# A change to a kernel

A Trainium2 kernel in raw Bass. Each change is traced through the code before it is run; then its result is given, and at the end why.

## The inputs

From the reference program:

~~~python
D_MODEL = 1024
BATCH = 1
SEQ = 128
DEPTH = 2
DEC_BATCH = 1
DEC_SEQ = 256
PAST_LEN = 128
GRID_W = 64
D_CONV = 512
CONV_K = 31
N_HEADS = 8
QK_NOPE = 64
QK_ROPE = 32
QK_DIM = QK_NOPE + QK_ROPE
V_DIM = 64
Q_LORA = 256
KV_LORA = 128
N_GROUPS = 4
EXPERTS_PER_GROUP = 4
N_EXPERTS = N_GROUPS * EXPERTS_PER_GROUP
TOP_K_IN_GROUP = 2
D_EXPERT = 256
ROPE_BASE = 10000.0
Q_BLOCK = 128
EPS = 1e-6
IN_W = 2 * D_CONV + Q_LORA + KV_LORA + QK_ROPE + 2 * D_MODEL
kernel_name = 'hybrid_conv_mla_hmoe_diffusion_step'
~~~

The reference program's inputs, by name, type and shape:

~~~text
x_prompt: float32 [1, 128, 1024]
x_sample: float32 [1, 256, 1024]
cache_ckv: float32 [1, 2, 128, 128]
cache_krope: float32 [1, 2, 128, 32]
c: float32 [1, 1024]
c_ctx: float32 [1024]
w_ada: float32 [2, 1024, 6144]
b_ada: float32 [2, 6144]
norm1: float32 [2, 1024]
w_in: float32 [2, 1024, 3488]
q_lora_norm: float32 [2, 256]
w_uq: float32 [2, 256, 768]
kv_lora_norm: float32 [2, 128]
w_ukv: float32 [2, 128, 1024]
q_norm: float32 [2, 96]
k_norm: float32 [2, 96]
w_o: float32 [2, 512, 1024]
conv_dw: float32 [2, 31, 512]
conv_dw_b: float32 [2, 512]
conv_ln_g: float32 [2, 512]
conv_ln_b: float32 [2, 512]
w_pw2: float32 [2, 512, 1024]
w_out: float32 [2, 1024, 1024]
norm2: float32 [2, 1024]
w_group: float32 [2, 1024, 4]
b_group: float32 [2, 4]
w_expert: float32 [2, 1024, 16]
b_expert: float32 [2, 16]
w1: float32 [2, 16, 1024, 256]
w3: float32 [2, 16, 1024, 256]
w2: float32 [2, 16, 256, 1024]
~~~

## The kernel

This version passes the check below. Parts that the changes do not touch are left out, as marked.

~~~python
from contextlib import ExitStack
import numpy as np
import concourse.bass as bass
from concourse import mybir
F32 = mybir.dt.float32
I32 = mybir.dt.int32
F32R = mybir.dt.float32r
ALU = mybir.AluOpType
ACT = mybir.ActivationFunctionType
AX_X = mybir.AxisListType.X
P = 128
LAYERS = 2
D = 1024
KD = D // P
# ... lines 15 to 20 left out
DC = 512
# ... lines 22 to 28 left out
LAT_W = QL + KVL + ROPE
SMALL = 296
GROUPS, EPG = 4, 4
# ... lines 32 to 51 left out
def pre_stream(l):
# ... lines 53 to 65 left out
        for c in range(KC):
            out += [("glu", c), next(ada)]
        out += [("uq", 0), ("ukv", 0)]
    for c in range(KD):
        out += [("gate", c)] + [next(ada) for _ in range(GATE_ADAS[l][c])]
    nxt = iter(range(ADA_FIRST))
    for name in ("wo", "pw2"):
        for c in range(2):
            out += [(name, c), ("next", next(nxt))]
    for c in range(4):
        out.append(("wout", c))
        out += [("next", next(nxt)) for _ in range(NEXT_WOUT[c])]
    assert not list(nxt)
    return out
PRE = [[e for e in pre_stream(l) if l < LAYERS - 1 or e[0] != "next"] for l in range(LAYERS)]
PRE_AT = [{e: n for n, e in enumerate(units)} for units in PRE]
PRE_UNITS = [len(units) for units in PRE]
PRE_BASE = [sum(PRE_UNITS[:l]) for l in range(LAYERS + 1)]
PAIR = 2
PAIRS = GROUPS // PAIR
PAIR_EXPERTS = PAIR * EPG
PAIR_UNITS = 3 * PAIR_EXPERTS
SPLIT = [e for e in PRE[0] if e[0] in ("lat", "glu", "gate", "wo", "pw2", "wout")]
SPLIT_AT = {e: n for n, e in enumerate(SPLIT)}
PRE_SPLITS = len(SPLIT)
EARLY_SPLITS = SPLIT_AT[("wo", 0)]
MOE_PLACES = 4
def place_of(n):
    if SPLIT_AT[("gate", 0)] <= n < EARLY_SPLITS:
        return (n - SPLIT_AT[("gate", 0)]) % 2
    return (n - EARLY_SPLITS + 2) % 3 if n >= EARLY_SPLITS else n % 3
def pair_stream():
    out = [("up", 0, 0), ("up", 0, 1)]
    for e in range(PAIR_EXPERTS - 1):
        out += [("up", e + 1, 0), ("up", e + 1, 1), ("down", e, 0)]
    return out + [("down", PAIR_EXPERTS - 1, 0)]
STREAM = pair_stream()
STREAM_AT = {e: n for n, e in enumerate(STREAM)}
_FIELDS = [("b_ada", 48), ("norm1", KD), ("norm2", KD), ("dw", KC * TAPS), ("dw_b", KC), ("ln_g", KC),
           ("ln_b", KC), ("q_lora", QL // P), ("kv_lora", 1), ("q_norm", QK), ("k_norm", QK),
           ("route_b", GROUPS + EXPERTS), ("route_w", KD * (GROUPS + EXPERTS)),
           ("cache_ckv", PAST), ("cache_kr", ROPE)]
FIELD = {}
NPAR = 0
for _n, _w in _FIELDS:
    FIELD[_n] = (NPAR, NPAR + _w)
    NPAR += _w
NR = GROUPS + EXPERTS
C_ID, C_ONE, C_TRI, C_SLOT, C_FOLD, C_ROPE, C_ORD, C_ADA = 0, 128, 256, 384, 512, 544, 544 + 64, 544 + 68
NCONST = C_ADA + 16
CONV_DIAG = 2 * KD - 3
CONV_PARTS = KD
QUAD = 32
QUADS = P // QUAD
CONV_GLU = [0, 8, 8, 10]
CONV_GATES = [12, 6, 6, 6, 6, 6, 6, 9]
BACK_BANKS = (2, 3, 6, 7, 0, 1, 4, 5)
# ... lines 123 to 129 stand in the diff
            out += [("sum", 0), ("sum", 1)]
        out += [("split", 3 * e + 5), ("turn", e)]
        if e == 2:
            out.append(("places", 0))
        out.append(("split", 3 * e + 6))
    out += [("gate", PAIR_EXPERTS - 1), ("split", PAIR_UNITS + 1), ("turn", PAIR_EXPERTS - 1)]
    out += [("gather", 0), ("gather", 1), ("split", PAIR_UNITS + 2), ("sum", 2), ("sum", 3), ("gather", 2),
            ("gather", 3), ("weights", 0)]
    return [(kind, n) for kind, n in out
            if not last or kind not in ("gather", "weights") and not (kind == "split" and n >= PAIR_UNITS)]
def adas_after(l, kind, c):
    n = PRE_AT[l][(kind, c)] + 1
    out = []
    while n < PRE_UNITS[l] and PRE[l][n][0] in ("ada", "next"):
        out.append(PRE[l][n])
        n += 1
    return out
LATT_AFTER = 2
HROW_EARLY = 5
SHIFT_ROWS = 32
SCORES = H * TT
TURN_LAG = 4
WEIGH_LAG = 6
STEPS = SCORES + WEIGH_LAG
PROBS = 7
TURNED = 4
SCORE_BANKS = (0, 1, 2)
TURN_BANKS = (3, 4, ADA_BANK)
WO_AHEAD = {SCORES: 0, SCORES + 2: 1, SCORES + 4: 2, STEPS - 1: 3}
def score_of(i):
    p, t, a = i // (2 * TT), i % (2 * TT) // 2, i % 2
    return 2 * p + a, t
def attention_steps():
    out = []
    for i in range(STEPS):
        if i < SCORES:
            out.append(("scores", i))
        if 0 <= i - TURN_LAG < SCORES:
            out.append(("turn", i - TURN_LAG))
        n = i - WEIGH_LAG
        if n >= 0 and n % 2:
            out.append(("weigh", n // 2))
        if i in WO_AHEAD:
            out.append(("wo", WO_AHEAD[i]))
    return out
def pre_jobs():
    jobs = []
    def add(name, index, taker, bank=None):
        if bank is None:
            bank = add.next
            add.next = (add.next + 1) % add.banks
        jobs.append((name, index, bank, taker))
    add.next, add.banks = 0, ADA_BANK
    add("ss", 0, "act")
    for t in range(TT):
        add("lat", t, "dve", 4 + t)
    for c in range(KC):
        add("glu_a", c, "dve")
# ... lines 188 to 199 left out
    for c in range(KD):
        add("gate", 2 * c, "act")
        add("gate", 2 * c + 1, "act")
# ... lines 203 to 208 left out
    for kind, n in attention_steps():
        if kind == "scores":
            add("s", n, "act", SCORE_BANKS[n % 3])
        elif kind == "turn":
# ... lines 213 to 215 left out
    add.next, add.banks = 0, ADA_BANK
# ... lines 217 to 244 left out
def build(nc, wpre, wmoe, x0, cond, par_in, const_in, x_out, ckv_out, kr_out):
    ctx = ExitStack()
    with ctx:
# ... lines 248 to 281 left out
        exo = v3(place("exo", TT * 5, at=rs_at + 4 * TT * P), TT)
# ... lines 283 to 287 left out
        eps = place("eps", 2)
        counts = place("counts", 2 * LAYERS + 1, I32)
        rounds, before = counts[0:1, 0:LAYERS], counts[0:1, LAYERS:2 * LAYERS + 1]
# ... lines 291 to 384 left out
        ex = v3(sm(TT * 5), TT)
# ... lines 386 to 403 left out
        rms = rt(TT)
# ... lines 405 to 410 left out
        ps = ctx.enter_context(nc.psum_tensor("ps", [P, 8, 512], F32))
# ... lines 412 to 441 left out
        split_used = sem("split_used")
# ... lines 443 to 484 left out
        ex_in = sem("ex_in")
        ex_out = sem("ex_out")
# ... lines 487 to 502 left out
        x_moe = sem("x_moe")
# ... lines 504 to 508 left out
        def value_of(eng, e):
            return e if isinstance(e, int) else eng.snap(e)
# ... lines 511 to 518 left out
        def rounds_before(eng, l):
# ... lines 520 to 522 left out
            return eng.value_load(before[0:1, l:l + 1], min_val=0, max_val=3 * PAIRS * LAYERS)
# ... lines 524 to 558 left out
        def _(sp):
# ... lines 560 to 563 left out
            for l in range(LAYERS):
# ... lines 565 to 589 left out
                for pair in range(1, PAIRS):
# ... lines 591 to 593 left out
                with sp.If(n > 1):
                    with sp.Fori(1, n) as p:
                        with sp.Fori(0, PAIRS) as pair:
                            experts(done + p * PAIRS + pair, pair)
# ... lines 598 to 600 left out
            for c in range(0, KD, 2):
                sp.wait_ge(x_moe, total * KD + (c + 2))
# ... lines 603 to 629 left out
        def _(pe):
# ... lines 631 to 678 left out
            for l in range(LAYERS):
# ... lines 680 to 694 left out
                def split_unit(kind, c, chunks, width=None):
# ... lines 696 to 698 left out
                    hi, lo = (v3(a[place_of(n)][:, 0:used], chunks) for a in (w_hi, w_lo))
                    return lambda a, b: [(hi[:, d, a:b], lo[:, d, a:b]) for d in range(chunks)]
                def pairs(hi, lo, chunks, a, b):
                    return [(hi[:, d, a:b], lo[:, d, a:b]) for d in range(chunks)]
# ... lines 703 to 709 left out
                def ada(entry):
# ... lines 711 to 713 left out
                    if n == first_unit:
# ... lines 715 to 717 left out
                        else:
                            pe.wait_ge(x_moe, done * KD + (BACK_BANKS.index(ADA_BANK) + 1))
# ... lines 720 to 807 left out
                for c in range(KD):
                    w = split_unit("gate", c, KD)
                    for half in range(2):
                        out = begin("gate", 2 * c + half)
                        split_product(out[:, 0:TOK], w(half * P, (half + 1) * P), tokens).then_inc(psum_full, 1)
                    held.append(split_used)
                    for e in adas_after(l, "gate", c):
# ... lines 815 to 858 left out
                def wo_ahead(c):
                    n = SPLIT_AT[("wo", 0)]
                    hi, lo = (v3(a[place_of(n)], 4) for a in (w_hi, w_lo))
# ... lines 862 to 865 left out
                    split_product(begin("wo", c)[:, 0:TOK], [(hi[:, d, a:b], lo[:, d, a:b]) for d in range(3)],
                                  pairs(oT_hi, oT_lo, 3, 0, TOK), stop=False)
                for kind, n in attention_steps():
                    {"scores": scores, "turn": turn_probs, "weigh": weigh, "wo": wo_ahead}[kind](n)
                n = SPLIT_AT[("wo", 0)]
                hi, lo = (v3(a[place_of(n)], 4)[:, 3, :] for a in (w_hi, w_lo))
                wait_taken(pe, l, "oT", 3)
                for c in range(4):
                    a, b = c * P, (c + 1) * P
                    split_product(ps_of("wo", c)[:, 0:TOK], [(hi[:, a:b], lo[:, a:b])], pairs(oT_hi, oT_lo, 4, 0, TOK)[3:],
# ... lines 876 to 967 left out
                n = passes(pe, l)
                wait_taken(pe, l, "rank")
                wait_taken(pe, l, "srow")
                if l < LAYERS - 1:
                    pe.wait_ge(adaT_taken, batches_before(l, "next") + 1)
                settle(pe)
                def gather_weights(i):
                    n = EPG + 1
                    for b in range(PAIR):
                        m = product(ps[:, 7, FE + b * n:FE + (b + 1) * n], [pick[:, t, b * P:(b + 1) * P].bitcast(F32) for t in range(TT)],
                                    [cwr[:, t, :] for t in range(TT)])
                    m.then_inc(cwg_full, 1)
                def place_sums(i):
                    pe.wait_ge(pick_ready, i * PAIR + PAIR)
                    for t in range(TT):
                        m = mm(ps[:, 3, 0:PAIR * P], rms_rows[:, t, :], pick[:, t, :], start=(t == 0), stop=(t == TT - 1))
                        if t == 0:
                            first(m)
                    m.then_inc(ind_full, 1)
                def gather(i, quarter):
                    if quarter >= 2:
                        pe.wait_ge(hg_dve, i * QUARTERS + (quarter - 1))
                    for c in range(2):
                        out = ps[:, 4 + quarter % 2, c * PAIR * P:(c + 1) * PAIR * P]
                        f = 2 * quarter + c
                        for t in range(TT):
                            for part, src in enumerate((hrow_hi, hrow_lo)):
                                mm(out, src[:, t, f * P:(f + 1) * P], pick[:, t, :],
                                   start=(c + t + part == 0), stop=False)
                    if quarter == 0:
                        pe.wait_ge(ind_taken, i + 1)
                    for c in range(2):
                        out = ps[:, 4 + quarter % 2, c * PAIR * P:(c + 1) * PAIR * P]
                        rows = slice(QUAD * quarter, QUAD * (quarter + 1))
                        m = mm(out, srow[rows, c, :], places_sum[rows, :], start=False, stop=(c == 1))
                    m.then_inc(hg_full, 1)
                def pair_round(i, leads, last):
                    mbase = pe.snap(splits_before(pe, l, i) + PRE_SPLITS)
                    nxt = pe.snap(i + 1)
                    ex0 = pe.snap(i * PAIR_EXPERTS)
                    def up(e, half):
                        m = STREAM_AT[("up", e, half)]
                        at = e // EPG * P
                        wait_made(pe, mbase, m)
                        if e == 0:
                            pe.wait_ge(hg_dve, i * QUARTERS + (2 * half + 2))
                        if half == 0:
                            if e < 2:
                                pe.wait_ge(x_moe, i * KD + (BACK_BANKS.index(2 + e) + 1))
                            else:
                                pe.wait_ge(hm_ready, ex0 + (e - 1))
                        hi, lo = v3(w_hi[m % MOE_PLACES], 4), v3(w_lo[m % MOE_PLACES], 4)
                        m = split_product(
                            ps[:, 2 + e % 2, :], [(hg_hi[:, 4 * half + d, at:at + P], hg_lo[:, 4 * half + d, at:at + P])
                                                   for d in range(4)],
                            [(hi[:, d, :], lo[:, d, :]) for d in range(4)], start=(half == 0), stop=(half == 1))
                        if half == 1:
                            m.then_inc(hid_full, 1)
# ... lines 1026 to 1033 stand in the diff
                                   ).then_inc(hT_full, 1)
                    def down(e):
                        m = STREAM_AT[("down", e, 0)]
                        wait_made(pe, mbase, m)
                        pe.wait_ge(hT_taken, ex0 + (e + 1))
                        if e == EPG:
                            pe.wait_ge(y_dve, i * (2 * PAIR) + 2)
                        hi, lo = v3(w_hi[m % MOE_PLACES], 2), v3(w_lo[m % MOE_PLACES], 2)
                        for half in range(2):
                            a, b = half * 512, (half + 1) * 512
                            m = split_product(
                                ps[:, half, :], [(hT_hi[:, e % 2, c, :], hT_lo[e % 2][:, c, :]) for c in range(2)],
                                [(hi[:, c, a:b], lo[:, c, a:b]) for c in range(2)],
                                start=(e % EPG == 0), stop=(e % EPG == EPG - 1))
                        m.then_inc(w2_done, 1)
                        held.append(split_used)
                    def back(c, b):
                        if b == 1 and c in (0, KD // 2):
                            pe.wait_ge(y_dve, i * (2 * PAIR) + (2 + c // (KD // 2) + 1))
                        out = ps[:, BACK_BANKS[c], 0:TOK]
                        first(mm(out, y_hi[b][:, c * P:(c + 1) * P], pickT[b], start=(b == 0), stop=False))
                        m = mm(out, y_lo[b][:, c * P:(c + 1) * P], pickT[b], start=False, stop=(b == PAIR - 1))
                        if b == PAIR - 1:
                            m.then_inc(back_full, 1)
                    up(0, 0)
                    up(0, 1)
                    if leads:
                        pe.wait_ge(cw_ready, pe.snap(i + PAIRS))
                        gather_weights(i)
# ... lines 1063 to 1073 stand in the diff
                            pe.wait_ge(pickT_taken, i * PAIR + PAIR)
                            place_sums(nxt)
                            gather(nxt, 0)
                            gather(nxt, 1)
                        down(e)
                    if not last:
                        gather(nxt, 2)
                        gather(nxt, 3)
                        gather_weights(nxt)
                    pe.wait_ge(pickT_taken, i * PAIR + PAIR)
                    for c in range(BACK_EARLY):
                        back(c, 0)
                    for c in range(BACK_EARLY):
                        back(c, 1)
                    for c in range(BACK_EARLY, KD):
                        bank = BACK_BANKS[c]
                        if not last and bank in (7, 4, 5):
                            if bank == 7:
                                pe.wait_ge(cwg_taken, nxt + 1)
                            else:
                                pe.wait_ge(hg_dve, nxt * QUARTERS + (bank - 1))
                        if c == KD // 2:
                            pe.wait_ge(y_dve, i * (2 * PAIR) + 2 * PAIR)
                        back(c, 0)
                        back(c, 1)
                    assert not held
                with pe.Fori(0, n) as p:
                    i0 = pe.snap(done + p * PAIRS)
                    pe.wait_ge(x_moe, i0 * KD + KD)
                    place_sums(i0)
                    for quarter in range(QUARTERS):
                        gather(i0, quarter)
                    for pair in range(PAIRS):
                        pair_round(pe.snap(i0 + pair) if pair else i0, pair == 0, pair == PAIRS - 1)
        @block.scalar
        def _(act):
            af = nc.scalar.activation
            count = [0]
            def chain(ins):
                count[0] += 1
                ins.then_inc(act_order, 1)
                act.wait_ge(act_order, count[0])
            def rewind():
                if count[0]:
                    act.sem_clear(act_order)
                    count[0] = 0
            act.wait_ge(loaded, 32)
            af(cond_sb[:, :, :], cond_sb[:, :, :], ACT.Silu).then_inc(cond_ready, 1)
            act.wait_ge(set_up, 1)
            for l in range(LAYERS):
                done = rounds_before(act, l)
                base = splits_before(act, l, done)
                base16 = landed16(act, done)
                act.wait_ge(x_loaded, 16)
                def hi(n):
                    make_hi(act, l, base, base16, n)
                def norm():
                    for c in range(KD):
                        act.wait_ge(x_moe, done * KD + (c + 1))
                        af(h[:, c, :], x[:, c, :], ACT.Square).then_inc(sq_ready, 1)
                    if l > 0:
                        hi(0)
                    wait_full(act, l, "ss", 0)
                    af(rs[:, 0:TOK], ps_of("ss", 0)[:, 0:TOK], ACT.Sqrt, bias=eps[:, 0:1],
                       scale=1.0 / D).then_inc(taken["act"], 1)
                    hi(1 if l > 0 else 0)
                    for c in range(KD):
# ... lines 1141 to 1146 left out
                        if l == 0 and c == 3:
                            hi(1)
                norm()
                hi(2)
# ... lines 1151 to 1157 left out
                af(lat_r[:, 0:3], lat_ss[:, 0:3], ACT.Sqrt, bias=eps[:, 0:1], scale=1.0 / QL)
                af(lat_r[:, 3:6], lat_ss[:, 3:6], ACT.Sqrt, bias=eps[:, 0:1], scale=1.0 / KVL).then_inc(lat_rms, 1)
                hi(3)
                hi(4)
                for c in range(KC):
# ... lines 1163 to 1166 left out
                    if c < KC - 1:
                        hi(5 + c)
# ... lines 1169 to 1196 left out
                af(head_r[:, 0:24], head_ss[:, 0:24], ACT.Sqrt, bias=eps[:, 1:2], scale=1.0)
                af(head_r[:, 24:56], head_ss[:, 24:56], ACT.Sqrt, bias=eps[:, 0:1], scale=1.0 / QK).then_inc(head_rooted, 1)
                for c in range(2 * KD):
                    wait_full(act, l, "gate", c)
                    af(gates[:, c, :], ps_of("gate", c)[:, 0:TOK], ACT.Sigmoid).then_inc(taken["act"], 1)
                    if c % 2 and 8 + c // 2 < EARLY_SPLITS:
                        hi(8 + c // 2)
# ... lines 1204 to 1210 left out
                af(rs[:, :], ps_of("var")[:, 0:Z_W], ACT.Sqrt, bias=eps[:, 0:1], scale=1.0 / DC).then_inc(taken["act"], 1)
# ... lines 1212 to 1214 left out
                def soft(i):
# ... lines 1216 to 1220 left out
                    af(probs[i % PROBS][:, 0:n], ps_of("s", i)[:, 0:n], ACT.Exp, bias=row_max[:, i:i + 1],
# ... lines 1222 to 1231 left out
                for i in range(STEPS):
# ... lines 1233 to 1237 left out
                    if i == SCORES // 4:
                        hi(EARLY_SPLITS)
# ... lines 1240 to 1242 left out
                hi(EARLY_SPLITS + 1)
                hi(EARLY_SPLITS + 2)
                act.wait_ge(z_normed, l + 1)
                for c in range(KC):
                    m = af(z[:, c, :], z[:, c, :], ACT.Silu, scale=pf("ln_g")[:, c:c + 1], bias=pf("ln_b")[:, c:c + 1])
# ... lines 1248 to 1251 left out
                hi(EARLY_SPLITS + 3)
                hi(EARLY_SPLITS + 4)
# ... lines 1254 to 1256 left out
                for c in range(KD):
                    act.wait_ge(sum_raw, l * KD + (c + 1))
                    af(h_hi[:, c, :], gates[:, c, :], ACT.Copy).then_inc(sum_hi_done, 1)
                    if c == KD // 2 - 1:
                        hi(EARLY_SPLITS + 5)
                for n in range(EARLY_SPLITS + 6, PRE_SPLITS):
                    hi(n)
# ... lines 1264 to 1266 left out
                for c in range(KD):
# ... lines 1268 to 1270 left out
                    if c == KD - 1:
                        af(rms[:, 0:1], eps[:, 0:1], ACT.Sqrt)
# ... lines 1273 to 1277 left out
                wait_full(act, l, "ss", 1)
                af(rms, ps_of("ss", 1)[:, 0:TT], ACT.Sqrt, bias=eps[:, 0:1], scale=1.0 / D).then_inc(taken["act"], 1)
                for c in range(HROW_EARLY, KD):
                    rows_top(c)
                act.wait_ge(routed, l + 1)
                n = passes(act, l)
                rewind()
                settle(act)
                def gathered(i, quarter):
                    act.wait_ge(hg_full, i * QUARTERS + (quarter + 1))
                    af(hg_hi[:, 2 * quarter:2 * quarter + 2, :], v3(ps[:, 4 + quarter % 2, :], 2), ACT.Copy
                       ).then_inc(hg_hi_done, 1)
                def sums_placed(i):
                    act.wait_ge(ind_full, i + 1)
                    af(places_sum, ps[:, 3, 0:PAIR * P], ACT.Copy).then_inc(ind_taken, 1)
                def make_hi_of(i):
                    mbase = act.snap(splits_before(act, l, i) + PRE_SPLITS)
                    m16 = act.snap(landed16(act, i))
                    def hi(m):
                        act.wait_ge(w_landed[moe_slot(l, m)], m16 + turns_in(l, PRE_UNITS[l] + m))
                        act.wait_ge(split_used, mbase + (m - MOE_PLACES + 1))
                        af(w_hi[m % MOE_PLACES], slot(moe_slot(l, m)), ACT.Copy).then_inc(split_hi, 1)
                    return hi
                def pair_round(i, last):
                    hi = make_hi_of(i)
                    nxt = act.snap(i + 1)
                    ex0 = act.snap(i * PAIR_EXPERTS)
                    def places(_):
                        for b in range(PAIR):
                            act.wait_ge(pickT_full, i * PAIR + (b + 1))
                            af(pickT[b], ps[:, 4 + b, 0:TOK], ACT.Copy).then_inc(pickT_taken, 1)
                    def silu(e):
                        act.wait_ge(hid_full, ex0 + (e + 1))
                        if e == 0:
                            act.wait_ge(cwg_taken, i + 1)
                        if e >= 2:
                            act.wait_ge(hm_ready, ex0 + (e - 1))
                        af(hs[:, e % 2, :], ps[:, 2 + e % 2, 0:FE], ACT.Silu, scale=cwg[:, e // EPG, EPG:EPG + 1]).then_inc(silu_done, 1)
                    def hT(e):
                        act.wait_ge(hT_full, ex0 + (e + 1))
                        if e >= 2:
                            act.wait_ge(w2_done, ex0 + (e - 1))
                        af(hT_hi[:, e % 2, :, :], v3(ps[:, 6 + e % 2, 0:FE], 2), ACT.Copy).then_inc(hT_hi_done, 1)
                    def total(n):
                        b, half = divmod(n, 2)
                        act.wait_ge(w2_done, ex0 + (b + 1) * EPG)
                        af(y_hi[b][:, half * 512:(half + 1) * 512], ps[:, half, :], ACT.Copy).then_inc(y_hi_done, 1)
                    for kind, n in pair_steps(last):
                        if kind == "gather":
                            if n == 0:
                                sums_placed(nxt)
                            gathered(nxt, n)
                        elif kind != "weights":
                            {"split": hi, "places": places, "gate": silu, "turn": hT, "sum": total}[kind](n)
                with act.Fori(0, n) as p:
                    i0 = act.snap(done + p * PAIRS)
                    hi = make_hi_of(i0)
# ... lines 1335 to 1346 stand in the diff
        @block.vector
        def _(dve):
            vt = nc.vector.tensor_tensor
            vs = nc.vector.tensor_scalar
            stt = nc.vector.scalar_tensor_tensor
            copy = nc.vector.tensor_copy
            count = [0]
            def mark(ins):
                count[0] += 1
                ins.then_inc(dve_order, 1)
                return count[0]
            def chain(ins):
                mark(ins)
                dve.wait_ge(dve_order, count[0])
            def rewind():
                dve.wait_ge(dve_order, count[0])
                dve.sem_clear(dve_order)
                count[0] = 0
            mark(nc.vector.memset(eps[:, 0:1], EPS))
            mark(nc.vector.memset(eps[:, 1:2], EPS * QK))
            chain(nc.vector.memset(condp[:, :, :], 0.0))
            nc.vector.memset(before, 0).then_inc(set_up, 1)
            dve.wait_ge(loaded, 32)
            dve.wait_ge(cond_ready, 1)
            copy(condp[:, :, COND_AT:COND_AT + 2], cond_sb[:, :, :]).then_inc(condp_ready, 1)
            mark(vs(oh_r[:, TT, :], const[:, 0:GROUPS], 0.0, None, ALU.mult))
            rewind()
            def ada_copy(batches):
                dve.wait_ge(ada_full, batches)
                copy(ada_rows, ps[:, ADA_BANK, 0:ADA_COLS]).then_inc(ada_taken, 1)
            def ada_finish(batches, out, bias, units):
                dve.wait_ge(adaT_full, batches)
                src = ps[:, ADA_BANK, 0:64].rearrange("p (c u s) -> p c u s", c=2, s=2)[:, :, 0:units, :]
                vt(out.rearrange("p (u c) s -> p c u s", c=2), src,
                   bias.rearrange("p (u c) -> p c u", c=2).unsqueeze(3).broadcast_to([P, 2, units, 2]), ALU.add
                   ).then_inc(adaT_taken, 1)
            def first_finish(b):
                dve.wait_ge(adaT_full, b + 1)
                src = ps[:, ADA_BANK, 0:64].rearrange("p (c u s) -> p c u s", c=2, s=2)[:, :, 0:2, :]
                out = mod[:, 0:2 * ADA_FIRST, :].rearrange("p (k b c) s -> p b c k s", k=2, c=2)[:, b]
                bias = const[:, C_ADA:C_ADA + 2 * ADA_FIRST].rearrange("p (k b c) -> p b c k", k=2, c=2)[:, b]
                vt(out, src, bias.unsqueeze(3).broadcast_to([P, 2, 2, 2]), ALU.add).then_inc(adaT_taken, 1)
            dve.sem_inc(split_lo, 1)
            dve.sem_inc(x_moe, KD)
            for l in range(LAYERS):
                done = rounds_before(dve, l)
                base = splits_before(dve, l, done)
                def add_squares(which, c):
                    dve.wait_ge(sq_ready, l * 2 * KD + (which * KD + c + 1))
                    m = vt(rs[:, 0:TOK], h[:, 0, :] if c == 1 else rs[:, 0:TOK], h[:, c, :], ALU.add)
                    if which == 1 and c == KD - 2:
                        m.then_inc(sums_ready, 1)
                    elif c < KD - 1:
                        chain(m)
                    else:
                        m.then_inc(squares_added, 1)
                for c in range(1, KD):
# ... lines 1404 to 1677 left out
                        m = vs(xa[:, c, a:b], x[:, c, a:b], amp[:, 1, c, st:st + 1], None, ALU.mult)
                    m.then_inc(xa_ready, 1)
                    if c % 2:
                        for n in splits:
                            lo(n)
                            break
                mark(copy(prev[0:1, :], before[0:1, l:l + 1]))
                wait_taken(dve, l, "ss", 1)
                mark(nc.vector.reciprocal(inv, rms))
                mark(nc.vector.reciprocal(cwr[:, :, EPG], rms))
                mark(vs(rms_flat, const[:, 0:TT * P], 0.0, None, ALU.mult))
                dve.wait_ge(dve_order, count[0])
                top = rms_rows.rearrange("p t (j n) -> p t j n", j=QUADS)
                mark(copy(top[:, 0, :, 0:3:2], rms[:, 0:1].unsqueeze(2).broadcast_to([P, QUADS, 2])))
                for t in range(1, TT):
                    mark(copy(top[:, t, :, 3:6:2], rms[:, t:t + 1].unsqueeze(2).broadcast_to([P, QUADS, 2])))
                dve.wait_ge(dve_order, count[0])
                mark(lower(top[:, 0, :, 1], rms[:, 0:1].broadcast_to([P, QUADS]), top[:, 0, :, 0]))
                mark(lower(top[:, 1:TT, :, 4], rms[:, 1:TT].unsqueeze(2).broadcast_to([P, TT - 1, QUADS]), top[:, 1:TT, :, 3]))
                def b4(a):
                    return a.unsqueeze(2).broadcast_to([P, TT, 4])
                def one_hot(dst, src, m):
                    chain(vt(tie, src, b4(m), ALU.is_ge))
                    chain(stt(tie, tie, -8.0, order4.unsqueeze(1).broadcast_to([P, TT, 4]), ALU.mult, ALU.add))
                    chain(nc.vector.tensor_reduce(low, tie, AX_X, ALU.min))
                    return vt(dst, tie, b4(low), ALU.is_equal)
                wait_full(dve, l, "lg")
                src = ps_of("lg")[:, 0:(TT + 2) * NR].rearrange("p (t n) -> p t n", n=NR)
                chain(vt(lshift, src[:, TT:TT + 2, :], pf("route_b").unsqueeze(1).broadcast_to([P, 2, NR]), ALU.add))
                for t in range(TT):
                    m = stt(lg[:, t, :], src[:, t, :], inv[:, t:t + 1], lshift[:, min(t, 1), :], ALU.mult, ALU.add)
                m.then_inc(taken["dve"], 1)
                wait_taken(dve, l, "lg")
                g_lg = lg[:, :, 0:GROUPS]
                chain(nc.vector.tensor_reduce(best, g_lg, AX_X, ALU.max))
                one_hot(oh_r[:, 0:TT, :], g_lg, best).then_inc(onehot_ready, 1)
                for c in range(HROW_EARLY, KD):
                    rows_rest(c)
                dve.wait_ge(onehot_ready, l + 1)
                wait_full(dve, l, "rank")
                rank = ps_of("rank")[:, 0:(TT + 1) * 4].rearrange("p (t n) -> p t n", n=4)
                mark(vt(tie, rank[:, 0:TT, :], oh_g, ALU.mult))
                nc.vector.tensor_reduce(most[:, 0:1], rank[:, TT, :], AX_X, ALU.max).then_inc(taken["dve"], 1)
                dve.wait_ge(dve_order, count[0])
                mark(nc.vector.tensor_reduce(pos, tie, AX_X, ALU.add))
                wait_taken(dve, l, "rank")
                chain(vs(most[:, 1:2], most[:, 0:1], float(P), 1.0, ALU.is_gt, ALU.add))
                chain(stt(most[:, 2:3], most[:, 0:1], float(2 * P), most[:, 1:2], ALU.is_gt, ALU.add))
                mark(copy(rounds[0:1, l:l + 1], most[0:1, 2:3]))
                chain(stt(low[0:1, 0:1], most[0:1, 2:3], float(PAIRS), prev[0:1, :], ALU.mult, ALU.add))
                copy(before[0:1, l + 1:l + 2], low[0:1, 0:1]).then_inc(routed, 1)
                dve.wait_ge(routed, l + 1)
                n = passes(dve, l)
                rewind()
                def make_pick(g):
                    for b in range(PAIR):
                        for t in range(TT):
# ... lines 1735 to 1741 stand in the diff
                        mark(vt(own, lg[:, t, GROUPS:NR].rearrange("p (g e) -> p e g", g=GROUPS),
                                oh_g[:, t, :].unsqueeze(1).broadcast_to([P, EPG, GROUPS]), ALU.mult))
                    dve.wait_ge(dve_order, count[0])
                    chain(nc.vector.tensor_reduce(e_own.rearrange("p t e -> p (t e)"),
# ... lines 1746 to 1751 stand in the diff
                def weigh_experts(i0):
                    chain(one_hot(oh_2, e_rest, m2))
                    dve.wait_ge(ex_out, dve.snap(i0 + PAIRS))
                    mark(nc.vector.tensor_reduce(gw, exo[:, :, 0:4], AX_X, ALU.add))
                    chain(vs(dn, exo[:, :, 4], 1.0, None, ALU.add))
                    chain(vt(dn, dn, gw, ALU.mult))
                    chain(nc.vector.reciprocal(v1, dn))
                    chain(vt(v1, v1, inv, ALU.mult))
                    chain(vt(v2, v1, exo[:, :, 4], ALU.mult))
                    mark(vt(cw, oh_1, b4(v1), ALU.mult))
                    chain(vt(cw2, oh_2, b4(v2), ALU.mult))
                    vt(cwr[:, :, 0:EPG], cw, cw2, ALU.add).then_inc(cw_ready, PAIRS)
                def weighed(i):
                    dve.wait_ge(cwg_full, i + 1)
                    copy(cwg, ps[:, 7, FE:FE + PAIR * (EPG + 1)].rearrange("p (b n) -> p b n", b=PAIR)).then_inc(cwg_taken, 1)
                def gathered(i, quarter):
                    dve.wait_ge(hg_hi_done, i * QUARTERS + (quarter + 1))
                    lower(hg_lo[:, 2 * quarter:2 * quarter + 2, :], v3(ps[:, 4 + quarter % 2, :], 2),
                          hg_hi[:, 2 * quarter:2 * quarter + 2, :]).then_inc(hg_dve, 1)
                def make_lo_of(i):
                    mbase = dve.snap(splits_before(dve, l, i) + PRE_SPLITS)
                    def lo(m):
                        dve.wait_ge(split_hi, mbase + (m + 1))
                        lower(w_lo[m % MOE_PLACES], slot(moe_slot(l, m)), w_hi[m % MOE_PLACES]).then_inc(split_lo, 1)
                    return lo
                def pair_round(i, pair, last):
                    lo = make_lo_of(i)
                    nxt = dve.snap(i + 1)
                    ex0 = dve.snap(i * PAIR_EXPERTS)
                    def gated(e):
                        dve.wait_ge(silu_done, ex0 + (e + 1))
                        if e == 0:
                            dve.wait_ge(cwg_taken, i + 1)
                        if e >= 2:
                            dve.wait_ge(hT_full, ex0 + (e - 1))
                        stt(hm[:, e % 2, :], hs[:, e % 2, :], cwg[:, e // EPG, e % EPG:e % EPG + 1], ps[:, 2 + e % 2, FE:2 * FE],
                            ALU.mult, ALU.mult).then_inc(hm_ready, 1)
                    def hT(e):
                        dve.wait_ge(hT_hi_done, ex0 + (e + 1))
                        lower(hT_lo[e % 2], v3(ps[:, 6 + e % 2, 0:FE], 2), hT_hi[:, e % 2, :, :]
                              ).then_inc(hT_taken, 1)
                    def places(_):
                        if not last:
                            dve.wait_ge(pickT_full, i * PAIR + PAIR)
                            make_pick((pair + 1) * PAIR)
                    def total(n):
                        b, half = divmod(n, 2)
                        dve.wait_ge(y_hi_done, i * (2 * PAIR) + (n + 1))
                        lo512, hi512 = half * 512, (half + 1) * 512
                        lower(y_lo[b][:, lo512:hi512], ps[:, half, :], y_hi[b][:, lo512:hi512]).then_inc(y_dve, 1)
                    for kind, n in pair_steps(last):
                        if kind == "gather":
                            gathered(nxt, n)
                        elif kind == "weights":
                            weighed(nxt)
                        else:
                            {"split": lo, "places": places, "gate": gated, "turn": hT, "sum": total}[kind](n)
                    for c, bank in enumerate(BACK_BANKS):
                        dve.wait_ge(back_full, i * KD + (c + 1))
                        for st, (a, b) in enumerate(((0, CTX), (CTX, TOK))):
                            m = stt(x[:, c, a:b], ps[:, bank, a:b], mod[:, 40 + c, st:st + 1], x[:, c, a:b],
                                    ALU.mult, ALU.add)
                        m.then_inc(x_moe, 1)
                    dve.wait_ge(x_moe, i * KD + 2 * KD)
# ... lines 1816 to 1826 stand in the diff
                    weigh_experts(i0)
                    lo(2)
                    weighed(i0)
                    for pair in range(PAIRS):
                        pair_round(dve.snap(i0 + pair) if pair else i0, pair, pair == PAIRS - 1)
                    chain(vs(pos, pos, -float(P), None, ALU.add))
                    rewind()
def _fold(w, cols):
    kk, n = w.shape
    return w.reshape(kk // P, P, n // cols, cols).transpose(2, 1, 0, 3).reshape(n // cols, P, kk // P * cols)
def _unit(a):
    out = np.zeros((P, UNIT), np.float32)
    out[:, :a.shape[1]] = a
    return out[None]
def _pre_units(w, l):
    w_in = w["w_in"][l]
    i0, i3 = 2 * DC, 2 * DC + LAT_W
    glu = w_in[:, :i0].reshape(D, 2, KC, P).transpose(0, 2, 1, 3).reshape(D, i0)
    latent = _fold(w_in[:, i0:i3], LAT_W).reshape(P, 2, 4 * LAT_W)
    ukv = w["w_ukv"][l].reshape(KVL, H, NOPE + VD)
    ukv = np.concatenate([ukv[:, :, :NOPE].reshape(KVL, -1), ukv[:, :, NOPE:].reshape(KVL, -1)], axis=1)
    by = {"lat": np.concatenate([_unit(latent[:, n]) for n in range(2)]), "glu": _fold(glu, 256),
          "gate": _fold(w_in[:, i3:], 256), "uq": _unit(_fold(w["w_uq"][l], H * QK)[0]), "ukv": _unit(ukv),
          "pw2": _fold(w["w_pw2"][l], 512), "wo": _fold(w["w_o"][l], 512), "wout": _fold(w["w_out"][l], 256),
          "ada": _fold(w["w_ada"][l], ADA_COLS), "first": _fold(w["w_ada"][l], ADA_COLS), "next": _fold(w["w_ada"][(l + 1) % LAYERS], ADA_COLS)}
    return np.stack([by[kind][n] for kind, n in PRE[l]])
def _moe_units(w, l):
    w13 = np.concatenate([w["w1"][l], w["w3"][l]], axis=2)
    up = w13.reshape(EXPERTS, 2, 4, P, 2 * FE).transpose(0, 1, 3, 2, 4).reshape(EXPERTS, 2, P, UNIT)
    down = w["w2"][l].reshape(EXPERTS, 2, P, D).transpose(0, 2, 1, 3).reshape(EXPERTS, P, UNIT)
    return np.stack([np.stack([up[pair * PAIR_EXPERTS + e, half] if kind == "up" else down[pair * PAIR_EXPERTS + e]
                               for kind, e, half in STREAM]) for pair in range(PAIRS)])
def _columns(a):
    return a.reshape(-1, P).T
def _params(w, l):
    row = lambda a: np.broadcast_to(a.reshape(1, -1), (P, a.size))
    route = np.concatenate([w["w_group"][l], w["w_expert"][l]], axis=1)
    parts = {
        "b_ada": np.concatenate([_columns(w["b_ada"][l])[:, 16:], _columns(w["b_ada"][(l + 1) % LAYERS])[:, :16]], axis=1),
        "norm1": _columns(w["norm1"][l]), "norm2": _columns(w["norm2"][l]),
        "dw": w["conv_dw"][l].reshape(TAPS, KC, P).transpose(2, 1, 0).reshape(P, -1),
        "dw_b": _columns(w["conv_dw_b"][l]), "ln_g": _columns(w["conv_ln_g"][l]), "ln_b": _columns(w["conv_ln_b"][l]),
        "q_lora": _columns(w["q_lora_norm"][l]), "kv_lora": _columns(w["kv_lora_norm"][l]),
        "q_norm": row(w["q_norm"][l]), "k_norm": row(w["k_norm"][l]),
        "route_b": row(np.concatenate([w["b_group"][l], w["b_expert"][l]])),
        "route_w": route.reshape(KD, P, NR).transpose(1, 0, 2).reshape(P, -1),
        "cache_ckv": w["cache_ckv"][0, l].T, "cache_kr": w["cache_krope"][0, l],
    }
    return np.concatenate([parts[n] for n, _ in _FIELDS], axis=1)
def _constants():
    c = np.zeros((P, C_ADA), np.float32)
    c[:, C_ID:C_ID + P] = np.eye(P)
    c[:, C_ONE:C_ONE + P] = 1.0
    c[:, C_TRI:C_TRI + P] = np.triu(np.ones((P, P)), 1)
    c[:, C_SLOT:C_SLOT + P] = np.arange(P)
    c[:, C_FOLD:C_FOLD + QUAD] = np.arange(P)[:, None] % QUAD == np.arange(QUAD)
    freqs = (np.float32(10000.0) ** (-np.arange(NF, dtype=np.float32) / np.float32(NF))).astype(np.float32)
    n = np.arange(LAT)
# ... lines 1885 to 1910 left out
~~~

## The check

Each version is built for the chip and then run in the instruction-level simulator with its race detector on. The run must end, and the outputs must be finite and agree with the reference within bounds. A version can fail by a data race, a semaphore race, a deadlock, NaN or inf, wrong values, a read of memory that it has not written, or a refusal by the build. The simulator fills memory that was never written with NaN and refuses most reads of bytes that still belong to an earlier tile.

## Change 1, to the kernel above

~~~diff
--- before.py
+++ after.py
@@ -123,7 +123,7 @@
 BACK_EARLY = 3
 QUARTERS = 4
 def pair_steps(last):
-    out = [("split", 3), ("split", 4), ("gate", 0), ("split", 5), ("turn", 0), ("split", 6)]
+    out = [("split", 3), ("gate", 0), ("split", 4), ("turn", 0), ("split", 5), ("split", 6)]
     for e in range(1, PAIR_EXPERTS - 1):
         out += [("gate", e), ("split", 3 * e + 4)]
         if e == EPG:
@@ -1026,8 +1026,6 @@
                         held.append(split_used)
                     def turn(e):
                         pe.wait_ge(hm_ready, ex0 + (e + 1))
-                        if e == 0:
-                            pe.wait_ge(x_moe, i * KD + KD)
                         if e >= 2:
                             pe.wait_ge(hT_taken, ex0 + (e - 1))
                         transposes(ps[:, 6 + e % 2, :], [hm[:, e % 2, b * P:(b + 1) * P] for b in range(2)]
@@ -1063,11 +1061,12 @@
                     for e in range(PAIR_EXPERTS):
                         if e < PAIR_EXPERTS - 1:
                             up(e + 1, 0)
-                        turn(e)
-                        if e == 1:
+                        if e == 0:
+                            pe.wait_ge(x_moe, i * KD + KD)
                             for b in range(PAIR):
                                 transposes(ps[:, 4 + b, :], [pick[:, t, b * P:(b + 1) * P].bitcast(F32) for t in range(TT)]
                                            ).then_inc(pickT_full, 1)
+                        turn(e)
                         if e < PAIR_EXPERTS - 1:
                             up(e + 1, 1)
                         elif not last:
@@ -1335,12 +1334,13 @@
                     hi(0)
                     sums_placed(i0)
                     gathered(i0, 0)
+                    hi(1)
                     gathered(i0, 1)
-                    hi(1)
+                    act.wait_ge(ex_in, act.snap(i0 + PAIRS))
+                    af(exo, ex, ACT.Exp).then_inc(ex_out, PAIRS)
                     gathered(i0, 2)
                     gathered(i0, 3)
-                    act.wait_ge(ex_in, act.snap(i0 + PAIRS))
-                    af(exo, ex, ACT.Exp).then_inc(ex_out, PAIRS)
+                    af(rms[:, 0:1], eps[:, 0:1], ACT.Silu)
                     hi(2)
                     for pair in range(PAIRS):
                         pair_round(act.snap(i0 + pair) if pair else i0, pair == PAIRS - 1)
@@ -1735,7 +1735,7 @@
                             m = vs(pick[:, t, b * P:(b + 1) * P], slot_no, pos[:, t:t + 1], oh_g[:, t, g + b:g + b + 1],
                                    ALU.is_equal, ALU.mult)
                         m.then_inc(pick_ready, 1)
-                def choose(i0):
+                def choose_first():
                     mark(vt(ex[:, :, 0:4], g_lg, b4(best), ALU.subtract))
                     for t in range(TT):
                         own = tmp16[:, t * 16:(t + 1) * 16].rearrange("p (e g) -> p e g", e=EPG)
@@ -1746,6 +1746,7 @@
                                                   tmp16.rearrange("p (n g) -> p n g", g=GROUPS), AX_X, ALU.add))
                     chain(nc.vector.tensor_reduce(m1, e_own, AX_X, ALU.max))
                     chain(one_hot(oh_1, e_own, m1))
+                def choose_second(i0):
                     chain(stt(e_rest, oh_1, -3.0e38, e_own, ALU.mult, ALU.add))
                     chain(nc.vector.tensor_reduce(m2, e_rest, AX_X, ALU.max))
                     vt(ex[:, :, 4], m2, m1, ALU.subtract).then_inc(ex_in, PAIRS)
@@ -1816,11 +1817,12 @@
                 with dve.Fori(0, n) as p:
                     i0 = dve.snap(done + p * PAIRS)
                     make_pick(0)
+                    choose_first()
                     lo = make_lo_of(i0)
                     lo(0)
+                    choose_second(i0)
                     gathered(i0, 0)
                     gathered(i0, 1)
-                    choose(i0)
                     lo(1)
                     gathered(i0, 2)
                     gathered(i0, 3)
~~~

### Trace

1. Hunks in order.
 - `pair_steps`: gate 0 moves ahead of split 4, and turn 0 ahead of split 5.
 - PE `turn`: loses `x_moe` wait for e == 0.
 - PE loop: the pick transposes (banks 4, 5, `pickT_full`) move from after turn(1) to before turn(0), behind that wait.
 - ACT pass head: `hi(1)` precedes `gathered(i0, 1)`, Exp precedes `gathered(i0, 2)`, and a new Silu writes `rms[:, 0:1]`.
 - DVE: `choose` is split in two, and both parts run before `gathered(i0, 0)`.

2. Split numbering. PE consumes up(0,0)=0, up(0,1)=1, up(1,0)=2, up(1,1)=3, down(0)=4, up(2,0)=5, up(2,1)=6. The list still emits 3, 4, 5, 6, then 7, 8, 9 for e=1, and 22, 23, 24 for e=6, then 25 and 26. Order is unchanged, so each `split_hi` and `split_lo` count names the same unit. Split 4 overwrites place 0 and waits for `split_used` mbase+1, unit 0. Closed.

3. Can the new list order deadlock? ACT does hi(3), then silu(0), which needs `hid_full` ex0+1 from up(0,1) and `cwg_taken` i+1. Units 0 and 1 are already split; DVE runs `weighed` before the round, or as the last step of the previous round. DVE does lo(3), then gated(0). PE up(1,0) needs unit 2, already made; turn(0) needs `hm_ready` ex0+1, from gated(0). Up(1,1) needs unit 3, made. Down(0) needs unit 4, which both engines do without waiting for turn(0)'s result, then hT(0). Up(2,0) needs unit 5, placed after turn 0, and turn 0 needs only PE's turn(0). No cycle. For e=7 the tail is unchanged.

4. Is banks 4/5 content still wanted when the transposes run at e=0? Gather quarters of pair i used them. `up(0, 0)` waits `hg_dve` 4i+2 and `up(0, 1)` waits 4i+4, so the fourth quarter has been read by DVE, and `hg_hi_done` preceded that, so by ACT. Back of round i-1 used banks 4 and 5 for c=6, 7: `x_moe` i*8+8 covers c=7 (the DVE initial increment is 8). At i=0 the count is 8, met. The banks hold pickT until ACT's places step in e=2; the next writer, gather(nxt) or, in the last round of a pass, the back matmuls, waits `pickT_taken` 2i+2. No other user of 4/5 lies between.

5. Turn(0) writes bank 6 and turn(1) bank 7, both after the moved wait on the same queue. Bank 7 columns FE.. are read by `weighed`; `hm_ready` follows `cwg_taken`, which turn(1) relies on. The removed line has its replacement just ahead.

6. Could DVE overwrite `pick` too early, since `pickT_full` rises sooner? `make_pick((pair + 1) * PAIR)` waits 2i+2. Remaining readers are gather(i) and `gather_weights(i)`. With leads, the latter is issued before the e loop; otherwise it is issued in the previous round. The Trainium skill's TensorE page states matmuls complete in program order, so the count implies both reads finished. PickT in SBUF: ACT writes it after `pickT_full`, itself behind the previous round's back matmuls.

7. Held release: up(1,0) leaves one `split_used` in `held`; now pick transposes follow it instead of turn(0)'s. The same helper followed up(1,0) before, with a chained increment too. Its body is left out.

8. ACT head: hi(0), sums, gathered 0, hi(1), gathered 1, Exp waits `ex_in` i0+2. DVE raises that in `choose_second`, before gathered 0, needing only split_hi from hi(0) through lo(0). DVE gathered 1 waits for ACT's gathered 1, after hi(1), which waits on a load and old uses. PE quarter 2 waits `hg_dve` 4i0+1. No loop. `exo` is read only after `ex_out`; pass two's Exp follows a new `ex_in`, after the old reads. Its placement lines are left out.

9. Silu writes `rms`. Who still reads it? DVE's `reciprocal(inv, rms)`, the `cwr` reciprocal, and the rms_rows copies and `lower` calls are marked, then later `dve_order` waits cover them before `routed`. ACT waits `routed` l+1 before the loop. `weigh_experts` uses `inv`, not `rms`. In the next layer ACT rewrites all of `rms` before DVE reads. Input `eps` is written at start. A repeated write in pass two follows ACT results consumed by other engines. Silu of a tiny finite value is finite.

10. Choose: `ex[:, :, 0:4]` is marked and covered by the `dve_order` wait; `oh_1` is chained before `choose_second`; m2 is chained before `ex_in`. `tie` and `low` are reused only after chained calls; `low`'s copy into `before` was waited through `routed`. In pass two `ex` was read by Exp before `ex_out`, awaited earlier. `lo(0)` writes only `w_lo[0]`.

11. No fault is established. The riskiest access is the early write of banks 4 and 5, closed by `hg_dve` 4i+4 and `x_moe` i*8+8; next is the `rms` write, closed by `routed`. The forecast is a pass, with residual risk in unseen aliases of `rms`, `tmp16` and `exo`.

Verdict before the run: it passes the check (chance of passing: 88 in 100).

### Result

The version passed the check. It also gave the right result on a Trainium2 chip.

## Why change 1 passed

A near version failed with a data race:

~~~text
PsumBankConflict: PSUM bank conflict (core 0): PE WRITE(ps) and the earlier DVE READ(ps) both use PSUM bank 4, partitions 0-31, and nothing orders them: the earlier instruction is DVE instruction #555 and engine PE is only synchronized with DVE instructions through #545.
[cut]
~~~

From that version to this one:

~~~diff
--- before.py
+++ after.py
@@ -1027,6 +1027,4 @@
                     def turn(e):
                         pe.wait_ge(hm_ready, ex0 + (e + 1))
-                        if e == 0:
-                            pe.wait_ge(x_moe, i * KD + KD)
                         if e >= 2:
                             pe.wait_ge(hT_taken, ex0 + (e - 1))
@@ -1065,4 +1063,5 @@
                             up(e + 1, 0)
                         if e == 0:
+                            pe.wait_ge(x_moe, i * KD + KD)
                             for b in range(PAIR):
                                 transposes(ps[:, 4 + b, :], [pick[:, t, b * P:(b + 1) * P].bitcast(F32) for t in range(TT)]
~~~

The place most easily broken is the pick transposes into `ps[:, 4 + b, :]`, which now run before `turn(0)`. In a pair round after the first of its pass, banks 4 and 5 were last read by DVE in the previous round's residual update: `BACK_BANKS` puts c=6 in bank 4 and c=7 in bank 5. `pe.wait_ge(x_moe, i * KD + KD)` now stands directly before the transposes and covers all eight chunks.

In the near version that wait was still inside `turn(e)`, after the transposes. The strongest `x_moe` wait ahead of them was then the one in `up(1, 0)`, `i * KD + 2`, which covers c=0 and c=1. The `hg_dve` waits cover only the gather reads, which come earlier than this update.

The ids fit. Each chunk issues two `stt` instructions, so if #545 ends c=1, #555 is the second one of c=6, the bank 4 read. The message does not print the operands, so this pairing is likely, not stated. The message gives the deciding rule: a PE write and a DVE read of one bank and the same partitions need an order. The PSUM page makes the same overlap a hardware collision. A leading round is covered anyway by the `x_moe` wait before `place_sums(i0)`.

The trace in hindsight. The forecast was right. Step 4 decided it: it named the previous round's back products in banks 4 and 5 (c=6, 7) and closed them with `x_moe` i*8+8, the wait whose late position broke the near version. Step 5 correctly notes that the same wait still precedes `turn(0)`. Two statements in it are false, and neither changes the forecast. Step 6 lists only `gather(i)` and `gather_weights(i)` as the other readers of `pick`, but `place_sums(i)` reads it too; it is issued before `gather(i)` on the same queue, so the same count covers it. Step 8 says that the placement lines of `exo` are left out, but `exo = v3(place("exo", TT * 5, at=rs_at + 4 * TT * P), TT)` is printed.

Step 7 rested on the left-out release helper, and step 8 on what else uses the bytes of `exo`, since `rs_at` and the neighbouring placements are left out; step 11 also left aliases of `rms` and `tmp16` open. The pass shows that the checker found no fault there, and the chip result was right.

To carry over. When a PSUM write moves earlier on the PE queue past a helper that contains a wait, check that the wait moves ahead of it, and recount what the remaining waits cover against the last reader of each bank, including the previous round's.
